# A change to a kernel

A Trainium2 kernel in Tile for eight cores. Each change is traced through the code before it is run; then its result is given, and at the end why.

## The inputs

From the reference program:

~~~python
D_MODEL = 1024
BATCH = 1
SEQ = 256
DEPTH = 2
N_MEM = 256
EPS = 1e-6
NEG = -1e30
NSA_HEAD_DIM = 64
NSA_HEADS = (D_MODEL // 2) // NSA_HEAD_DIM
NSA_KV_GROUPS = 2
NSA_Q_WIDTH = NSA_HEADS * NSA_HEAD_DIM
NSA_KV_WIDTH = NSA_KV_GROUPS * NSA_HEAD_DIM
L_CMP = 32
D_CMP = 16
CMP_HIDDEN = 2 * NSA_HEAD_DIM
L_SLC = 64
N_SLC_SEL = 16
WINDOW = 512
Q_BLOCK = 128
FORCE_BONUS = 1.0e3
SGU_WIDTH = D_MODEL // 4
SGU_GROUPS = 4
SGU_CHUNK = 128
POOL_WIDTH = D_MODEL // 4
POOL_WINDOWS = (2, 4, 8, 16)
N_BRANCH = 3
IN_SPLITS = (NSA_Q_WIDTH, 6 * NSA_KV_WIDTH, 3 * NSA_HEADS, 2 * SGU_WIDTH, POOL_WIDTH, N_BRANCH * D_MODEL)
IN_WIDTH = NSA_Q_WIDTH + 6 * NSA_KV_WIDTH + 3 * NSA_HEADS + 2 * SGU_WIDTH + POOL_WIDTH + N_BRANCH * D_MODEL
XA_HEADS = 4
XA_HEAD_DIM = 128
XA_WIDTH = XA_HEADS * XA_HEAD_DIM
PEER_HEADS = 8
PEER_KEYS = 128
PEER_EXPERTS = PEER_KEYS * PEER_KEYS
PEER_QDIM = 128
PEER_TOPK = 16
PEER_BLOCK = 128
kernel_name = "hybrid_nsa_sgu_pool_peer_block"
~~~

The reference program's inputs, by name, type and shape, before any split over the cores:

~~~text
x: bfloat16 [1, 256, 1024]
mem: bfloat16 [1, 256, 1024]
mix_norm: bfloat16 [2, 1024]
w_in: bfloat16 [2, 1024, 5144]
nsa_q_norm: bfloat16 [2, 64]
nsa_k_norm: bfloat16 [2, 3, 64]
cmp_pe: bfloat16 [2, 2, 32, 64]
cmp_w1: bfloat16 [2, 2, 32, 64, 128]
cmp_w2: bfloat16 [2, 2, 128, 64]
sgu_ln_g: bfloat16 [2, 256]
sgu_ln_b: bfloat16 [2, 256]
sgu_w: bfloat16 [2, 4, 128, 128]
sgu_b: bfloat16 [2, 4, 128]
pool_w: bfloat16 [2, 4, 64, 64]
pool_scale: bfloat16 [2, 256]
lift_a: bfloat16 [2, 512, 1024]
lift_b: bfloat16 [2, 256, 1024]
lift_c: bfloat16 [2, 256, 1024]
w_out: bfloat16 [2, 1024, 1024]
xa_norm: bfloat16 [2, 1024]
mem_norm: bfloat16 [2, 1024]
xa_wq: bfloat16 [2, 1024, 512]
xa_wk: bfloat16 [2, 1024, 512]
xa_wv: bfloat16 [2, 1024, 512]
xa_q_norm: bfloat16 [2, 128]
xa_k_norm: bfloat16 [2, 128]
xa_wo: bfloat16 [2, 512, 1024]
ffn_norm: bfloat16 [2, 1024]
peer_wq: bfloat16 [2, 1024, 1024]
peer_keys1: bfloat16 [2, 128, 64]
peer_keys2: bfloat16 [2, 128, 64]
peer_u: bfloat16 [2, 16384, 1024]
peer_v: bfloat16 [2, 16384, 1024]
~~~

## The kernel

This version passes the check below. Parts that the changes do not touch are left out, as marked.

~~~python
from concourse import bass, mybir
from concourse.kernels.custom_comms.mesh import (
    tile_mesh_allgather_device,
    tile_mesh_alltoall_device,
)
BF = mybir.dt.bfloat16
F16 = mybir.dt.float16
F32 = mybir.dt.float32
U32 = mybir.dt.uint32
A = mybir.ActivationFunctionType
O = mybir.AluOpType
AX = mybir.AxisListType.X
GROUPS = [list(range(8))]
GELU = "gelu_apprx_tanh_and_others"
LNEXP = "natural_log_exp_and_others"
C_GELU = 0.044715
S_GELU = 1.5957691216057308
NEG = -1e30
def input_shard_spec():
    e = (None, ("core_a", "core_b", "hbm"), None)
    return {"peer_u": e, "peer_v": e}
def bc(ap, axis, n):
    ap = ap.unsqueeze(axis)
    shape = list(ap.shape)
    shape[axis] = n
    return ap.to_broadcast(shape)
def kernel(tc, ins, outs):
    nc = tc.nc
    V, S, P, T, Y = nc.vector, nc.scalar, nc.gpsimd, nc.tensor, nc.sync
    pids = {}
    def pid_of(eng):
        if id(eng) not in pids:
            pids[id(eng)] = eng.partition_id()
        return pids[id(eng)]
    with tc.sbuf_pool(name="const", bufs=1) as cp, tc.sbuf_pool(name="wts", bufs=1) as wp, \
            tc.sbuf_pool(name="act", bufs=1) as ap, tc.sbuf_pool(name="wk", bufs=2) as kp, \
            tc.psum_pool(name="ps", bufs=1) as pp:
        def ps(shape, dt=F32, tag="a", bufs=None):
            return pp.tile(shape, dt, name="ps_" + tag, tag=tag, bufs=bufs or {"a": 3, "tr": 2, "s": 3}[tag])
        sp_ = tc.manual_schedule(engines={mybir.EngineType.SP})
        sp_.__enter__()
        xn = ap.tile([128, 2, 1024], BF, name="xn", tag="x4")
        xsrc = ins["x"][0].rearrange("(a p) d -> p a d", p=128)
        Y.dma_start(out=xn[:, 0, :], in_=xsrc[:, 0, :])
        S.dma_start(out=xn[:, 1, :], in_=xsrc[:, 1, :])
        rowsm = cp.tile([16, 128], BF, name="rowsm")
        S.dma_start(out=rowsm[:], in_=ins["mix_norm"].rearrange("l (k p) -> (l k) p", p=128))
        S.preload_act_table_set(LNEXP)
        W = {}
        def load_win(l, after=None):
            big = wp.tile([128, 16384], BF, name="bigA", tag="A32")
            W["bigA"] = big
            w = big[:, 0:8736].rearrange("p (k c) -> p k c", k=8)
            if after is not None:
                P.tensor_copy(w[0:1, 0, 0:1], after)
            src = ins["w_in"][l].rearrange("(k p) c -> p k c", p=128)
            def ld(eng, o, n, col):
                eng.dma_start(out=w[:, :, o:o + n], in_=src[:, :, bass.ds(col, n)])
            r = pid_of(Y)
            g, q2 = r // 4, r // 2
            ld(Y, 0, 64, r * 64)
            ld(Y, 384, 64, g * 64 + (512 + 256))
            ld(Y, 448, 64, g * 64 + (512 + 512))
            ld(Y, 128, 64, g * 64 + 512)
            ld(Y, 256, 64, g * 64 + (512 + 128))
            ld(Y, 512, 64, g * 64 + (512 + 384))
            ld(Y, 576, 64, g * 64 + (512 + 640))
            ld(Y, 640, 3, r * 3 + 1280)
            ld(Y, 644, 256, 1304 + 256)
            ld(Y, 964, 64, q2 * 64 + 1304)
            ld(Y, 1028, 64, q2 * 64 + 1816)
            W["in"] = w
        def dup_win():
            w = W["in"]
            for o in (0, 128, 256):
                P.tensor_copy(w[:, :, o + 64:o + 128], w[:, :, o:o + 64])
        def dup_sgu():
            w = W["in"]
            rp = pid_of(P)
            P.tensor_copy(w[:, :, 900:964], w[:, :, bass.ds((rp // 2) * 64 + 644, 64)])
        def load_merge(l):
            w = wp.tile([128, 8, 384], BF, name="wmg", tag="pqA")
            W["mg"] = w
            r = pid_of(Y)
            src = ins["w_in"][l].rearrange("(k p) c -> p k c", p=128)
            for n in range(3):
                Y.dma_start(out=w[:, :, 128 * n:128 * n + 128], in_=src[:, :, bass.ds(r * 128 + (2072 + 1024 * n), 128)])
# ... lines 88 to 90 left out
        idf = cp.tile([128, 128], F32, name="idf")
        P.memset(idf[:], 1.0)
        P.affine_select(out=idf[:], in_=idf[:], pattern=[[-1, 128]], compare_op=O.is_equal, fill=0.0, base=0, channel_multiplier=1)
        idb = cp.tile([128, 128], BF, name="idb")
        P.memset(idb[:], 1.0)
        P.affine_select(out=idb[:], in_=idb[:], pattern=[[-1, 128]], compare_op=O.is_equal, fill=0.0, base=0, channel_multiplier=1)
        rows = cp.tile([128, 128], BF, name="rows")
        rows2 = cp.tile([64, 128], BF, name="rows2")
        V.memset(rows[:], 0.0)
        S.dma_start(out=rows[68:70, 0:64], in_=ins["nsa_q_norm"][:, :])
        S.dma_start(out=rows[68:70, 64:128], in_=ins["nsa_q_norm"][:, :])
        S.dma_start(out=rows[70:72, :], in_=ins["nsa_k_norm"][:, 1:3, :].rearrange("l a d -> l (a d)"))
        ones = cp.tile([128, 128], F32, name="ones")
        V.memset(ones[:], 1.0)
        eps = cp.tile([128, 1], F32, name="eps")
        V.memset(eps[:], 1e-6)
        one1 = cp.tile([128, 1], F32, name="one1")
# ... lines 108 to 116 left out
        def rstd_from(out, in_, n):
            S.activation(out=out, in_=in_, func=A.Ln, bias=eps[0:out.shape[0], 0:1], scale=1.0 / n)
            return S.activation(out=out, in_=out, func=A.Exp, scale=-0.5)
        H = ap.tile([128, 8, 2, 256], F16, name="H0", tag="H")
        s0 = wp.tile([128, 2048], F32, name="s0", tag="pqB")
        s1_ = wp.tile([128, 2048], F32, name="s1", tag="pqA")
        st = cp.tile([128, 4], F32, name="st")
        junk = s1_[:, 0:1024]
        def warm(n):
            p = ps([128, 4, 128], tag="s")
            for _ in range(n):
                T.matmul(p[:], lhsT=idb[:], rhs=bc(idb[:], 1, 4), start=True, stop=True)
        def x0_stage():
# ... lines 130 to 134 left out
                p = ps([128, 4, 256], BF, tag="tr")
# ... lines 136 to 143 left out
            D = s1_[:, 1024:1280]
# ... lines 145 to 149 left out
            R = s1_[:, 1280:1536]
            V.tensor_copy(R, pr[:])
            for k in range(8):
                hk = s0[:, 256 * k:256 * k + 256]
                V.scalar_tensor_tensor(hk, xT[k // 4][:, k % 4, :], colsm[:, k:k + 1], R, O.mult, O.mult)
                S.activation(out=H[:, k, 0, :], in_=hk, func=A.Copy)
                (V if k % 2 else P).tensor_tensor(H[:, k, 1, :], hk, H[:, k, 0, :], O.subtract)
        bones = cp.tile([128, 128], F32, name="bones")
# ... lines 158 to 160 left out
        onesb = cp.tile([1, 64], BF, name="onesb")
        V.memset(onesb[:], 1.0)
        mneg = cp.tile([128, 128], BF, name="mneg")
        V.memset(mneg[:], 0.0)
        cneg = cp.tile([128, 2, 15], BF, name="cneg")
        V.memset(cneg[:], 0.0)
        cmask = cp.tile([128, 2, 15], F32, name="cmask")
        V.memset(cmask[:], 1.0)
        colsm = cp.tile([128, 16], F32, name="colsm")
# ... lines 170 to 179 left out
        onesB = cp.tile([128, 128], BF, name="onesB")
        P.tensor_copy(onesB[:], ones[:])
        bonesB = cp.tile([128, 128], BF, name="bonesB")
        P.tensor_copy(bonesB[:], bones[:])
        m0_.__exit__(None, None, None)
        idh = cp.tile([128, 128], F16, name="idh")
        iota_i = cp.tile([128, 128], mybir.dt.int32, name="iota_i")
        iob = cp.tile([128, 128], BF, name="iob")
        self_ = cp.tile([128, 32], F32, name="self")
        selh = cp.tile([128, 32], F16, name="selh")
        mblk = cp.tile([128, 4], F32, name="mblk")
        mb16 = cp.tile([128, 4, 16], F16, name="mb16")
        ti = cp.tile([128, 16], mybir.dt.int32, name="ti")
        tpos = cp.tile([128, 16], F32, name="tpos")
        icnt = cp.tile([128, 4, 16], F32, name="icnt")
        iwin = cp.tile([128, 4], F32, name="iwin")
        def late_consts():
            V.tensor_copy(idh[:], idf[:])
            P.iota(iota_i[:], pattern=[[1, 128]], base=0, channel_multiplier=0)
            V.tensor_copy(iob[:], iota_i[:])
            V.tensor_copy(self_[:], idf[:, 0:32])
            for h in range(1, 4):
                V.tensor_tensor(self_[:], self_[:], idf[:, 32 * h:32 * h + 32], O.add)
            V.tensor_copy(selh[:], self_[:])
            V.tensor_reduce(out=mblk[:], in_=idf[:].rearrange("p (h t) -> p h t", h=4), axis=AX, op=O.add)
            V.tensor_copy(mb16[:], bc(mblk[:], 2, 16))
            P.iota(ti[:], pattern=[[1, 16]], base=1, channel_multiplier=0)
# ... lines 207 to 211 left out
        cols = cp.tile([128, 128], F32, name="cols")
        cols2 = cp.tile([128, 64], F32, name="cols2")
        qg = cp.tile([128, 4], F32, name="qg")
        G_MIX, G_XA, G_MEM, G_FFN = 0, 16, 32, 48
        def col(i):
            return cols[:, i:i + 1]
        xo = ap.tile([32, 1024], BF, name="xo", tag="PO")
        P.dma_start(out=xo[:], in_=ins["x"][0, bass.ds(rq * 32, 32), :])
        X = ap.tile([128, 8, 32], F32, name="X")
        def late_cols():
            pt = ps([128, 128], BF, tag="tr")
            T.transpose(pt[:], rows[:], idb[:])
            V.tensor_copy(cols[:], pt[:])
            pt = ps([128, 64], BF, tag="tr")
            T.transpose(pt[:], rows2[:], idb[0:64, 0:64])
            V.tensor_copy(cols2[:], pt[:])
            V.tensor_scalar(qg[:, 0:2], cols[:, 68:70], 0.125, None, O.mult)
            V.tensor_scalar(qg[:, 2:4], cols[:, 64:66], 128 ** -0.5, None, O.mult)
        def x_own():
            p = ps([128, 8, 32], BF, tag="tr")
            for k in range(8):
                T.transpose(p[:, k, :], xo[:, k * 128:k * 128 + 128], idb[0:32, 0:32])
            V.tensor_copy(X[:], p[:])
        pre = {}
        def pin(ins_, after):
            tc.add_manual_dep(ins_.ins, after.ins.name,
                              mybir.DependencyInfo(mybir.DependencyClass.NoSync, mybir.DependencyReason.DATA), reason="order")
        def split(hi, lo, src, tmp_src=None):
            V.tensor_copy(hi, src)
            if lo is not None:
                V.tensor_tensor(lo, src, hi, O.subtract)
        def gelu(out, src_ps, shape, tag):
            p, n = shape
            t = kp.tile([128, 320], F32, name="g_t", tag="g_t")[0:p, 0:n]
            S.activation(out=t, in_=src_ps, func=A.Square)
            V.scalar_tensor_tensor(t, t, 1.0 / C_GELU, src_ps, O.add, O.mult)
            V.tensor_scalar(t, t, -25.0 / C_GELU, None, O.max)
            S.activation(out=t, in_=t, func=A.Exp, scale=-S_GELU * C_GELU)
            S.activation(out=t, in_=t, func=A.Ln, bias=one1[0:p, 0:1])
            S.activation(out=t, in_=t, func=A.Exp, scale=-1.0)
            V.tensor_tensor(out, src_ps, t, O.mult)
        def norm_T(x, gain, hi, lo):
            d = F32 if lo is not None else BF
            sq = kp.tile([128, 8, 32], d, name="n_sq", tag="n_sq", bufs=1)
            S.activation(out=sq[:], in_=x, func=A.Square)
            p = ps([128, 32], tag="s")
            if lo is not None:
                s1 = kp.tile([128, 32], F32, name="n_s1", tag="n_s1", bufs=1)
# ... lines 260 to 264 left out
            xg = kp.tile([128, 8, 32], F32, name="n_xg", tag="n_xg", bufs=1)
            V.tensor_tensor(xg[:], x, bc(gain, 2, 32), O.mult)
            r = kp.tile([128, 32], F32, name="n_r", tag="n_r")
# ... lines 268 to 274 left out
        def load_a(l):
            r = pid_of(Y)
            if l == 0:
                cw = W["bigA"][:, 12288:16384]
            else:
                cw = wp.tile([128, 4096], BF, name="cw", tag="pqB")[:]
            cw = cw.rearrange("p (c a e) -> p c a e", c=2, a=16)
            for c in range(2):
                w1 = ins["cmp_w1"][l, c]
                for b in range(2):
                    Y.dma_start(out=cw[64 * b:64 * b + 64, c], in_=w1[16 * b:16 * b + 16].rearrange("a d e -> d a e"))
            W["cmp1"] = cw
            c2 = wp.tile([128, 2, 64], BF, name="cmp2", tag="cmp2")
            Y.dma_start(out=c2[:], in_=ins["cmp_w2"][l].rearrange("c e d -> e c d"))
            W["cmp2"] = c2
            sw = wp.tile([128, 128], BF, name="sguw", tag="sguw")
            Y.dma_start(out=sw[:], in_=ins["sgu_w"][l, bass.ds(r // 2, 1), :, :].rearrange("a t s -> (a t) s"))
            W["sguw"] = sw
            sb = wp.tile([1, 128], BF, name="sgub", tag="sgub")
            Y.dma_start(out=sb[:], in_=ins["sgu_b"][l, bass.ds(r // 2, 1), :])
            W["sgub"] = sb
            gb = wp.tile([128, 2, 64], BF, name="sgugb", tag="sgugb")
            Y.dma_start(out=gb[:, 0, :], in_=ins["sgu_ln_g"][l, bass.ds((r // 2) * 64, 64)].partition_broadcast(128))
            Y.dma_start(out=gb[:, 1, :], in_=ins["sgu_ln_b"][l, bass.ds((r // 2) * 64, 64)].partition_broadcast(128))
            W["sgugb"] = gb
            pw = wp.tile([128, 64], BF, name="poolw", tag="poolw")
            Y.dma_start(out=pw[64:128, :], in_=ins["pool_w"][l, bass.ds(r // 2, 1), :, :].rearrange("a c d -> (a c) d"))
            W["poolw"] = pw
            la = wp.tile([128, 12, 128], BF, name="lift", tag="lift")
            Y.dma_start(out=la[0:64, 0:8, :], in_=ins["lift_a"][l].rearrange("(h p) c -> p h c", p=64)[:, :, bass.ds(r * 128, 128)])
            Y.dma_start(out=la[0:64, 8:12, :], in_=ins["lift_b"][l].rearrange("(h p) c -> p h c", p=64)[:, :, bass.ds(r * 128, 128)])
            Y.dma_start(out=la[64:128, 0:4, :], in_=ins["lift_c"][l].rearrange("(h p) c -> p h c", p=64)[:, :, bass.ds(r * 128, 128)])
            W["lift"] = la
        def load_b(l, after=None):
            big = wp.tile([128, 16384], BF, name="bigB", tag="B32")
            if after is not None:
                P.tensor_copy(big[0:1, 0:1], after)
            o = 0
            for nm, src, kk, n in (("wo", "w_out", 8, 1024), ("xq", "xa_wq", 8, 512), ("xo", "xa_wo", 4, 1024)):
                t = big[:, o:o + kk * n].rearrange("p (k c) -> p k c", k=kk)
                o += kk * n
                W[nm] = t
                v = ins[src][l].rearrange("(k p) c -> p k c", p=128)
                for k in range(0, kk, 4):
                    Y.dma_start(out=t[:, k:k + 4, :], in_=v[:, k:k + 4, :])
        def load_c(l, half):
            t = wp.tile([128, 4, 1024], BF, name="pq", tag="pqA" if half else "pqB")
            Y.dma_start(out=t[:], in_=ins["peer_wq"][l].rearrange("(k p) c -> p k c", p=128)[:, 4 * half:4 * half + 4, :])
            W["pq", half] = t
            if half:
                kn = wp.tile([128, 128], BF, name="pkn", tag="pkn")
                Y.dma_start(out=kn[:, 0:64], in_=ins["peer_keys1"][l])
                Y.dma_start(out=kn[:, 64:128], in_=ins["peer_keys2"][l])
                W["pkn"] = kn
        KVR = {}
        memT = {}
        def mem_load():
            r = pid_of(Y)
            mn = kp.tile([128, 1024], BF, name="mn", tag="un", bufs=2)
            Y.dma_start(out=mn[:], in_=ins["mem"][0, bass.ds((r % 2) * 128, 128), :])
            memT["mn"] = mn
        def mem_prep():
            mn = memT["mn"]
            ms_ = kp.tile([128, 1024], F32, name="mscr", tag="un", bufs=2)
# ... lines 339 to 342 left out
            m = ap.tile([128, 8, 128], F32, name="memT")
            for k in range(0, 8, 2):
                p = ps([128, 256], tag="tr")
# ... lines 346 to 349 left out
        def kv_load(l):
            r = pid_of(Y)
            wkv = ap.tile([128, 2, 8, 128], BF, name="wkv", tag="h4" if l else "x4")
            memT[l] = wkv
            for i, nm in enumerate(("xa_wk", "xa_wv")):
                Y.dma_start(out=wkv[:, i], in_=ins[nm][l].rearrange("(k p) c -> p k c", p=128)[:, :, bass.ds((r // 2) * 128, 128)])
        def kv_mh(l):
            np_ = 2 if l == 0 else 1
            m = memT["m"]
            mh = ap.tile([128, 8, 2, 128], F16, name="mhT", tag="PO")
            g = bc(cols[:, G_MEM + 8 * l:G_MEM + 8 * l + 8], 2, 128)
            if np_ == 2:
                mg_ = kp.tile([128, 1024], F32, name="mscr", tag="un", bufs=2)
# ... lines 363 to 369 left out
        def kv_prep(l):
            np_ = 2 if l == 0 else 1
            DT = F32 if l == 0 else F16
# ... lines 373 to 383 left out
            kv = ap.tile([128, 2, 128], DT, name="kvp", tag="kvp")
            V.tensor_copy(kv[:, 1, :], pv[:])
            sq = kp.tile([128, 128], F32, name="kv_sq", tag="kv_sq", bufs=1)
# ... lines 387 to 389 left out
            rs = kp.tile([128, 128], F32, name="kv_r", tag="kv_r", bufs=1)
            rstd_from(rs[:], p2[:], 128)
            V.scalar_tensor_tensor(kv[:, 0, :], pk[:], col(66 + l), rs[:], O.mult, O.mult)
            kvr = ap.tile([128, 8, 2, 128], DT, name="kvr", tag="kvr1" if l else "kvr")
# ... lines 394 to 396 left out
        UT = {}
        def u_alloc(l):
            big = wp.tile([128, 16384], BF, name="bigU", tag="A32")
            UT["ut"] = big[:].rearrange("p (a k e) -> p a k e", a=16, k=8)
        UN = {}
        def u_dma(l, b):
            un = kp.tile([128, 2, 1024], BF, name="un", tag="un", bufs=2)
            Y.dma_start(out=un[:], in_=ins["peer_u"][l, b * 256:(b + 1) * 256, :].rearrange("(a p) d -> p a d", p=128))
            UN[b] = un
        def u_block(l, b):
            ut = UT["ut"]
            un = UN[b]
            for j in range(2):
                a = 2 * b + j
                p = ps([128, 8, 128], BF, tag="tr")
                for k in range(8):
                    T.transpose(p[:, k, :], un[:, j, k * 128:(k + 1) * 128], idb[:])
                V.tensor_copy(ut[:, a, 0:4], p[:, 0:4])
                S.activation(out=ut[:, a, 4:8], in_=p[:, 4:8], func=A.Copy)
            if b + 2 < 8:
                u_dma(l, b + 2)
        def load_v(l, after):
            big = wp.tile([128, 16384], BF, name="bigV", tag="B32")
            vt = big[:].rearrange("p (a d) -> p a d", a=16)
            P.tensor_copy(vt[0:1, 0, 0:1], after)
            for a in range(0, 16, 4):
                Y.dma_start(out=vt[:, a:a + 4, :], in_=ins["peer_v"][l, a * 128:(a + 4) * 128, :].rearrange("(a p) d -> p a d", p=128))
            UT["vt"] = vt
        def layer(l, H, X, Hr=None):
# ... lines 426 to 429 left out
            def hmm(out, lhsT, hsrc=None):
                n = 8 * np_
                for i in range(n):
                    k, j = divmod(i, np_)
                    if hsrc is None:
                        rhs = H[:, k, j, :] if l == 0 else Hr[:, :, k, :]
                    else:
                        rhs = hsrc[:, k, j, :]
                    T.matmul(out, lhsT=lhsT(k), rhs=rhs, start=i == 0, stop=i == n - 1)
            def hmm_nat(out, hsrc, lo, hi, rhs):
                n = 8 * np_
                for i in range(n):
                    k, j = divmod(i, np_)
                    T.matmul(out, lhsT=hsrc[:, k, j, lo:hi], rhs=rhs(k), start=i == 0, stop=i == n - 1)
            def headnorm(pz, gain, name):
                sq = kp.tile([128, 256], SQ, name="h_sq", tag="h_sq", bufs=2)
                S.activation(out=sq[:], in_=pz[:], func=A.Square)
                p2 = ps([128, 256], tag="s")
                T.matmul(p2[:], lhsT=BON[:], rhs=sq[:], start=True, stop=True)
                r = kp.tile([128, 256], F32, name="h_r", tag="h_r", bufs=2)
                rstd_from(r[:], p2[:], 64)
                o = ap.tile([128, 256], DT, name=name, tag=name)
                V.scalar_tensor_tensor(o[:], pz[:], gain, r[:], O.mult, O.mult)
                return o
# ... lines 454 to 458 left out
            def first(k):
                for t, o in ((pq, 0), (pk, 384), (prs[0], 128), (prs[1], 256)):
                    for j in range(np_):
                        T.matmul(t[:], lhsT=w[:, k, o:o + 128], rhs=H[:, k, j, :] if l == 0 else Hr[:, :, k, :],
                                 start=k + j == 0, stop=k == 7 and j == np_ - 1)
# ... lines 464 to 471 left out
            OP = ap.tile([128, np_, 384], F16, name="OP", tag="OP")
            P.memset(OP[64:128, :, 256:384], 0.0)
            Hc = ap.tile([128, 8, np_, 128], F16, name="Hc", tag="h4")
            V.tensor_copy(Hc[:], H[:, :, 0:np_, bass.ds((rv % 2) * 128, 128)])
            vsw = ap.tile([128, 2, 2, 64], DT, name="vsw", tag="vsw")
            gat = ap.tile([128, 2, 3], F32, name="gat", tag="gat")
            def nat_v(a):
                pv = ps([128, 131], tag="a")
                hmm_nat(pv[:], H, a * 128, a * 128 + 128, lambda k: w[:, k, 512:643])
                V.tensor_copy(vsw[:, a], pv[:, 0:128].rearrange("p (a b) -> p a b", a=2))
                V.tensor_scalar(gat[:, a, :], pv[:, 128:131], -80.0, None, O.max)
            Xc = []
            for c in range(2):
                raw = kp.tile([128, 256], F32, name="raw", tag="raw", bufs=2)
                S.activation(out=raw[:], in_=prs[c][:], func=A.Copy)
                xc = ap.tile([128, np_, 16, 15], F16, name=f"xc{c}", tag=f"xc{c}")
                xf = kp.tile([128, 16, 15], F32, name="xf", tag="xf", bufs=1)
# ... lines 489 to 503 left out
            for c in range(2):
# ... lines 505 to 509 left out
                hg = kp.tile([128, 15], F32, name="hg", tag="hg")
                gelu(hg[:], ph[:], (128, 15), "c")
                hd = kp.tile([128, 2, 15], F16, name="hd", tag=f"hd{c}")
# ... lines 513 to 516 left out
            vg = ap.tile([128, 320], F32, name="vg", tag="vg")
            gelu(vg[:], pv[:], (128, 320), "v")
            bs = kp.tile([128, 6], F32, name="bs", tag="bs")
            V.bn_stats(out=bs[:], in_=vg[:, 0:256])
            mv = kp.tile([128, 2], F32, name="mv", tag="mv")
            V.bn_aggr(out=mv[:], in_=bs[:])
            rl = kp.tile([128, 1], F32, name="rl", tag="rl")
            rstd_from(rl[:], mv[:, 1:2], 1)
            vn = kp.tile([128, 64], F32, name="vn", tag="vn")
# ... lines 526 to 528 left out
            vh = kp.tile([128, 2, 64], F16, name="vh", tag="vh")
            split(vh[:, 0], vh[:, 1] if np_ == 2 else None, vn[:])
            PT = [ap.tile([128, 384], DT, name=f"pt{b}", tag=f"pt{b}") for b in range(2)]
            PE_ = {}
            def score(b, a):
# ... lines 534 to 538 left out
                m = kp.tile([128, 3], F32, name="sm", tag="sm", bufs=4)
                V.tensor_reduce(out=m[:, 0:1], in_=pS[:, 0:nk], axis=AX, op=O.max, negate=True)
                pe_ = kp.tile([128, 256], DT, name="pe_", tag="pe_", bufs=3)
# ... lines 542 to 545 left out
            def trans(b):
                pt = ps([128, 384], DT, tag="tr")
                for a in range(2):
                    for k in range(a + 1):
                        o = a * 128 if k == 0 else 256
                        T.transpose(pt[:, o:o + 128], PE_[b, a][:, k * 128:k * 128 + 128], ident[:])
                if b == 0:
                    S.activation(out=PT[b][:], in_=pt[:], func=A.Copy)
                else:
                    V.tensor_copy(PT[b][:], pt[:])
# ... lines 556 to 559 left out
            G3 = ap.tile([128, 3, 256], F32, name="G3", tag="G3")
            def gate(n):
                pg = ps([128, 256], tag="a")
                hmm(pg[:], lambda k: W["mg"][:, k, 128 * n:128 * n + 128])
                V.tensor_scalar(G3[:, n, :], pg[:], -40.0, None, O.max)
# ... lines 565 to 570 left out
            vc = kp.tile([15, 64], DT, name="vc", tag="vc", bufs=1)
# ... lines 572 to 575 left out
            sq = kp.tile([64, 15], F32, name="c_sq", tag="c_sq")
# ... lines 577 to 579 left out
            rc = kp.tile([64, 15], F32, name="c_r", tag="c_r")
            rstd_from(rc[:], p2[:], 64)
            kc = kp.tile([64, 15], DT, name="kc", tag="kc")
# ... lines 583 to 585 left out
            ug = kp.tile([64, 128], F32, name="ug", tag="ug", bufs=1)
# ... lines 587 to 591 left out
            mc = kp.tile([128, 2], F32, name="mc", tag="mc")
            V.tensor_reduce(out=mc[:], in_=pcs[:], axis=AX, op=O.max)
            ce = kp.tile([128, 2, 15], F32, name="ce", tag="ce")
# ... lines 595 to 601 left out
            cw_ = kp.tile([128, 2, 15], DT, name="cw_", tag="cw_")
# ... lines 603 to 610 left out
            wsum = ap.tile([128, 5, 256], F32, name="wsum", tag="scr12")
# ... lines 612 to 619 left out
            dsel = kp.tile([128, 256], F32, name="dsel", tag="dsel", bufs=1)
# ... lines 621 to 625 left out
            dh = kp.tile([128, 2, 256], F16, name="dh", tag="dh", bufs=1)
            split(dh[hi, 0], dh[hi, 1] if np_ == 2 else None, dsel[hi])
            pt = ps([128, 128], BF, tag="tr")
            T.transpose(pt[:], W["sguw"][:], idb[:])
            swT = kp.tile([128, 128], BF, name="swT", tag="swT", bufs=1)
# ... lines 631 to 633 left out
            ptc = ps([15, 256], DT, tag="tr")
            for a in range(2):
                T.transpose(ptc[:, a * 128:a * 128 + 128], cw_[:, a, :], ident[:])
            PTc = kp.tile([15, 256], DT, name="PTc", tag="PTc", bufs=1)
# ... lines 638 to 655 left out
            OA = ap.tile([128, 8, np_, 384], F16, name="OA", tag="scr12")
            tile_mesh_allgather_device(tc, OA[:].rearrange("p r j f -> p r (j f)"), OP[:].rearrange("p j f -> p (j f)"),
                                       "R p f -> S p R f", replica_groups=GROUPS)
            def sig(n0, n1):
                g = G3[:, n0:n1, :]
                S.activation(out=g, in_=g, func=A.Exp, scale=-1.0)
                S.activation(out=g, in_=g, func=A.Ln, bias=one1[:, 0:1])
                S.activation(out=g, in_=g, func=A.Exp, scale=-1.0)
# ... lines 664 to 676 left out
            ms = kp.tile([128, 256], F32, name="ms", tag="ms", bufs=1)
            mt = kp.tile([128, 256], F32, name="mt", tag="mt", bufs=1)
# ... lines 679 to 697 left out
            MP = ap.tile([128, 8, np_, 32], F16, name="MP", tag="MP")
            m3 = ms[:].rearrange("p (r t) -> p r t", r=8)
            split(MP[:, :, 0, :], MP[:, :, 1, :] if np_ == 2 else None, m3)
            MR = ap.tile([128, 8, np_, 32], F16, name="MR", tag="MR")
# ... lines 702 to 707 left out
            def proj(wt, nk, src):
                po = ps([128, 8, 32], tag="s")
                n = nk * np_
                for dc in range(8):
                    for i in range(n):
                        k, j = divmod(i, np_)
                        T.matmul(po[:, dc, :], lhsT=wt[:, k, dc * 128:dc * 128 + 128], rhs=src(k, j), start=i == 0, stop=i == n - 1)
                V.tensor_tensor(X[:], X[:], po[:], O.add)
            proj(W["wo"], 8, lambda k, j: MR[:, k, j, :])
            hx = kp.tile([128, 2, 8, 32], F16, name="hx", tag="hx", bufs=1)
# ... lines 718 to 726 left out
            sq = kp.tile([128, 128], SQ, name="xq_sq", tag="kv_sq", bufs=1)
# ... lines 728 to 730 left out
            rx = kp.tile([128, 128], F32, name="xq_r", tag="kv_r", bufs=1)
            rstd_from(rx[:], p2[:], 128)
            xq = kp.tile([128, 128], DT, name="xqn", tag="xqn", bufs=1)
# ... lines 734 to 737 left out
            for h in range(4):
                for m in range(2):
                    T.matmul(pS[32 * h:32 * h + 32, m * 128:m * 128 + 128], lhsT=xq[:, 32 * h:32 * h + 32], rhs=kvr[:, 2 * h + m, 0, :],
                             start=True, stop=True)
            m = kp.tile([128, 3], F32, name="xm", tag="sm", bufs=4)
            V.tensor_reduce(out=m[:, 0:1], in_=pS[:], axis=AX, op=O.max, negate=True)
            pe_ = kp.tile([128, 256], DT, name="xpe", tag="pe_", bufs=3)
            S.activation(out=pe_[:], in_=pS[:], func=A.Exp, bias=m[:, 0:1], accum_out=m[:, 1:2])
            V.reciprocal(m[:, 2:3], m[:, 1:2])
            V.tensor_scalar(pe_[:], pe_[:], m[:, 2:3], None, O.mult)
            u_block(l, 5)
            pt = ps([128, 2, 128], DT, tag="tr")
            for a in range(2):
                T.transpose(pt[:, a, :], pe_[:, a * 128:a * 128 + 128], ident[:])
            xpt = kp.tile([128, 2, 128], DT, name="xpt", tag="xpt", bufs=1)
            V.tensor_copy(xpt[:], pt[:])
            u_block(l, 6)
            pt = ps([128, 128], BF, tag="tr")
            T.transpose(pt[:], W["pkn"][:], idb[:])
            kT = kp.tile([128, 128], DT, name="kT", tag="kT", bufs=1)
            S.activation(out=kT[:], in_=pt[:], func=A.Copy)
            po = ps([128, 4, 32], tag="s")
            for h in range(4):
                for a in range(2):
                    T.matmul(po[:, h, :], lhsT=kvr[:, 2 * h + a, 1, :], rhs=xpt[:, a, h * 32:h * 32 + 32], start=a == 0, stop=a == 1)
            xoh = kp.tile([128, 2, 4, 32], F16, name="xoh", tag="xoh", bufs=1)
            split(xoh[:, 0], xoh[:, 1] if np_ == 2 else None, po[:])
            proj(W["xo"], 4, lambda k, j: xoh[:, j, k, :])
            hf = kp.tile([128, 2, 8, 32], F16, name="hf", tag="hf", bufs=1)
            last_r = norm_T(X[:], cols[:, G_FFN + 8 * l:G_FFN + 8 * l + 8], hf[:, 0], hf[:, 1] if np_ == 2 else None)
            HF = ap.tile([128, 8, 8, 32], F16, name="HF", tag="h4")
            tile_mesh_allgather_device(tc, HF[:].rearrange("p r k t -> p r (k t)"), hf[:, 0].rearrange("p k t -> p (k t)"),
                                       "R p f -> S p R f", replica_groups=GROUPS)
            u_block(l, 7)
            load_v(l, HF[0:1, 0, 0, 0:1])
# ... lines 773 to 776 left out
            if l == 0:
                load_a(1)
                load_merge(1)
# ... lines 780 to 785 left out
            q = kp.tile([128, 256], DT, name="rq", tag="rq", bufs=1)
            V.tensor_copy(q[:, 0:128], pq[:, 0:4, :].rearrange("p a b -> p (a b)"))
            S.activation(out=q[:, 128:256], in_=pq[:, 4:8, :].rearrange("p a b -> p (a b)"), func=A.Copy)
            S12 = ap.tile([128, 2, 2, 128], F32, name="S12", tag="S12")
            for b in range(2):
                p_ = ps([128, 2, 128], tag="s")
                sl = slice(64 * b, 64 * b + 64)
                for hh in range(2):
                    T.matmul(p_[:, hh, :], lhsT=q[sl, hh * 128:hh * 128 + 128], rhs=kT[sl, :], start=True, stop=True)
                if b == 0:
                    V.tensor_copy(S12[:, :, b, :], p_[:])
                else:
                    S.activation(out=S12[:, :, b, :], in_=p_[:], func=A.Copy)
            V12 = kp.tile([128, 2, 2, 16], F32, name="V12", tag="V12")
            I12 = kp.tile([128, 2, 2, 16], U32, name="I12", tag="I12")
            def top16(vals, idxs, data, tmp):
                V.max(out=vals[:, 0:8], in_=data)
                V.max_index(out=idxs[:, 0:8], in_max=vals[:, 0:8], in_values=data)
                V.match_replace(out=tmp, in_to_replace=vals[:, 0:8], in_values=data, imm_value=-3e38)
                V.max(out=vals[:, 8:16], in_=tmp)
                V.max_index(out=idxs[:, 8:16], in_max=vals[:, 8:16], in_values=tmp)
            for b in range(2):
                for hh in range(2):
                    tmp = kp.tile([128, 128], F32, name="tk", tag="tk2", bufs=1)
                    top16(V12[:, hh, b], I12[:, hh, b], S12[:, hh, b, :], tmp[:])
            I12f = kp.tile([128, 2, 2, 16], BF, name="I12f", tag="I12f")
            V.tensor_copy(I12f[:], I12[:])
            cv = kp.tile([128, 2, 16], F32, name="cv", tag="cv")
            ci = kp.tile([128, 2, 16], U32, name="ci", tag="ci")
            for hh in range(2):
                cand = kp.tile([128, 112], F32, name="cand", tag="cand", bufs=1)
                v1, v2 = V12[:, hh, 0], V12[:, hh, 1]
                V.tensor_tensor(cand[:, 0:64].rearrange("p (a b) -> p a b", b=16), bc(v1[:, 0:4], 2, 16), bc(v2, 1, 4), O.add)
                V.tensor_tensor(cand[:, 64:112].rearrange("p (a b) -> p a b", b=4), bc(v1[:, 4:16], 2, 4), bc(v2[:, 0:4], 1, 12), O.add)
                tmp = kp.tile([128, 128], F32, name="tk2", tag="tk2", bufs=1)
                top16(cv[:, hh], ci[:, hh], cand[:], tmp[:, 0:112])
            wv = kp.tile([128, 2, 16], F32, name="wv", tag="wv")
            V.tensor_tensor(wv[:], cv[:], cv[:, :, 0:1].to_broadcast([128, 2, 16]), O.subtract)
            Dall = kp.tile([128, 3, 2, 16], F16, name="Dall", tag="Dall", bufs=1)
            rk = kp.tile([128, 4, 2, 16], U32, name="rk", tag="rk", bufs=1)
            rkf = kp.tile([128, 2, 2, 16], F32, name="rkf", tag="rkf", bufs=1)
            V.tensor_scalar(rk[:, 0], ci[:], 4, None, O.logical_shift_right)
            V.tensor_scalar(rk[:, 1], ci[:], 2, None, O.logical_shift_right)
            V.scalar_tensor_tensor(rkf[:, 0], rk[:, 1], -12.0, rk[:, 0], O.add, O.max)
            def eq_of(b):
                eq = kp.tile([128, 2, 16, 16], BF, name="eq", tag="eq", bufs=2)
                V.tensor_tensor(eq[:], bc(rkf[:, b], 3, 16), bc(bc(iob[:, 0:16], 1, 16), 1, 2), O.is_equal)
                return eq
            eq0 = eq_of(0)
            P.tensor_tensor(eq0[:], eq0[:], bc(I12f[:, :, 0, :], 2, 16), O.mult)
            V.tensor_scalar(rk[:, 2], ci[:], 12, None, O.bitwise_and)
            V.tensor_scalar(rk[:, 3], ci[:], 3, None, O.bitwise_and)
            V.scalar_tensor_tensor(rkf[:, 1], ci[:], 64.0, rk[:, 2], O.is_lt, O.mult)
            V.tensor_tensor(rkf[:, 1], rkf[:, 1], rk[:, 3], O.add)
            eq1 = eq_of(1)
            V.tensor_tensor(eq1[:], eq1[:], bc(I12f[:, :, 1, :], 2, 16), O.mult)
            with nc.allow_low_precision("small integers"):
                V.tensor_reduce(out=Dall[:, 1], in_=eq1[:], axis=AX, op=O.add)
                V.tensor_reduce(out=Dall[:, 0], in_=eq0[:], axis=AX, op=O.add)
            ut, vt = UT["ut"], UT["vt"]
            act = ap.tile([128, 16, 256], F16, name="act", tag="scr12")
            def scores(a):
                nonlocal gl
                pu = ps([128, 2, 256], tag="a")
                for j in range(2):
                    for k in range(8):
                        T.matmul(pu[:, j, :], lhsT=ut[:, a + j, k, :], rhs=HF[:, :, k, :], start=k == 0, stop=k == 7)
                gi = S.activation(out=act[:, a:a + 2, :], in_=pu[:], func=A.Gelu_apprx_tanh)
                pin(gi, gl)
                gl = gi
            for a in range(0, 10, 2):
                scores(a)
# ... lines 858 to 863 left out
            ws = kp.tile([128, 2], F32, name="ws", tag="ws")
            V.tensor_reduce(out=ws[:], in_=wv[:], axis=AX, op=O.add)
            V.reciprocal(ws[:], ws[:])
            V.tensor_tensor(Dall[:, 2], wv[:], bc(ws[:], 2, 16), O.mult)
            Db = kp.tile([128, 6, 4, 16], F16, name="Db", tag="Db", bufs=1)
            V.tensor_tensor(Db[:], bc(Dall[:].rearrange("p q h k -> p (q h) k"), 2, 4), bc(mb16[:], 1, 6), O.mult)
            AB = kp.tile([128, 3, 32], F32, name="AB", tag="AB", bufs=1)
            for hh in range(2):
                pr = ps([128, 3, 32], tag="s")
                sl = slice(64 * hh, 64 * hh + 64)
                for q3 in range(3):
                    T.matmul(pr[sl, q3, :], lhsT=Db[:, q3 * 2 + hh].rearrange("p a b -> p (a b)"), rhs=selh[:], start=True, stop=True)
                if hh:
                    S.activation(out=AB[sl], in_=pr[sl], func=A.Copy)
                else:
                    V.tensor_copy(AB[sl], pr[sl])
            nB = kp.tile([128, 2, 32], F32, name="nB", tag="nB", bufs=1)
# ... lines 881 to 884 left out
            Gt = ap.tile([128, 2, 8, 16, 16], F16, name="Gt", tag="kvr")
            GR = ap.tile([128, 2, 8, 16, 16], F16, name="GR", tag="H")
            av = act[:].rearrange("p a (r t) -> p a r t", r=8)
            def weigh(h2):
                tk = slice(16 * h2, 16 * h2 + 16)
                for a in range(0, 16, 4):
                    x_ = av[:, a:a + 4, :, tk]
                    V.tensor_tensor(x_, x_, GR[:, h2, :, a:a + 4, :].rearrange("p r a t -> p a r t"), O.mult)
            lastcp = None
            for t4 in range(0, 32, 4):
                hf2 = t4 // 16
                pg = ps([128, 4, 128], tag="s")
                for t in range(t4, t4 + 4):
                    oa = kp.tile([128, 128], F16, name="oa", tag="oa", bufs=4)
                    ob = kp.tile([128, 128], F16, name="ob", tag="ob", bufs=6)
                    At, Bt, Wt = AB[:, 0, t:t + 1], AB[:, 1, t:t + 1], AB[:, 2, t:t + 1]
                    if t % 4 == 1 or t % 8 == 7:
                        P.tensor_scalar(ob[:], iob[:], Bt, Wt, O.is_equal, O.mult)
                        V.tensor_scalar(oa[:], iob[:], At, None, O.is_equal)
                    elif t % 4 == 2:
                        S.activation(out=ob[:], in_=iob[:], func=A.Abs, bias=nB[:, 0, t:t + 1])
                        S.activation(out=ob[:], in_=ob[:], func=A.Relu, bias=Wt, scale=nB[:, 1, t:t + 1])
                        V.tensor_scalar(oa[:], iob[:], At, None, O.is_equal)
                    else:
                        V.tensor_scalar(oa[:], iob[:], At, None, O.is_equal)
                        V.tensor_scalar(ob[:], iob[:], Bt, Wt, O.is_equal, O.mult)
                    T.matmul(pg[:, t - t4, :], lhsT=ob[:], rhs=oa[:], start=True, stop=True)
                lastcp = S.activation(out=Gt[:, hf2].rearrange("p r a t -> p t (r a)")[:, t4 % 16:t4 % 16 + 4, :], in_=pg[:], func=A.Copy)
                if t4 % 16 == 12:
                    tile_mesh_alltoall_device(tc, GR[:, hf2].rearrange("p r a t -> p r (a t)"), Gt[:, hf2].rearrange("p r a t -> p r (a t)"),
                                              replica_groups=GROUPS)
                if t4 == 24:
                    weigh(0)
# ... lines 918 to 921 left out
            if l == 0:
                load_win(1, GR[0:1, 1, 0, 0, 0:1])
                dup_win()
                dup_sgu()
            PO = ap.tile([128, 2, 8, 8, 16], F16, name="PO", tag="PO")
            PR = ap.tile([128, 2, 8, 8, 16], F16, name="PR", tag="x4")
            for h2 in range(2):
                tk = slice(16 * h2, 16 * h2 + 16)
                if h2:
                    weigh(1)
                for dc in range(0, 8, 2):
                    pv = ps([128, 2, 128], tag="a")
                    for j in range(2):
                        for a in range(16):
                            T.matmul(pv[:, j, :], lhsT=vt[:, a, (dc + j) * 128:(dc + j) * 128 + 128], rhs=av[:, a, :, tk], start=a == 0, stop=a == 15)
                    o = PO[:, h2, :, dc:dc + 2, :].rearrange("p r k t -> p k r t")
                    i_ = pv[:].rearrange("p k (r t) -> p k r t", r=8)
                    if dc % 4:
                        S.activation(out=o, in_=i_, func=A.Copy)
                    else:
                        V.tensor_copy(o, i_)
                tile_mesh_alltoall_device(tc, PR[:, h2].rearrange("p r k t -> p r (k t)"), PO[:, h2].rearrange("p r k t -> p r (k t)"),
                                          replica_groups=GROUPS)
            for h2 in range(2):
                pf = ps([128, 128], tag="s")
                for r in range(8):
                    T.matmul(pf[:], lhsT=idh[:], rhs=PR[:, h2, r].rearrange("p k t -> p (k t)"), start=r == 0, stop=r == 7)
                xs = X[:, :, 16 * h2:16 * h2 + 16]
                V.tensor_tensor(xs, xs, pf[:].rearrange("p (k t) -> p k t", k=8), O.add)
        load_a(0)
        mem_load()
        kv_load(0)
        load_merge(0)
        load_b(0)
        load_c(0, 0)
        layer(0, H, X)
        hm = kp.tile([128, 8, 32], F16, name="hm", tag="hm", bufs=1)
        norm_T(X[:], colsm[:, 8:16], hm[:], None, )
        H1r = ap.tile([128, 8, 8, 32], F16, name="H1r", tag="PO")
        tile_mesh_allgather_device(tc, H1r[:].rearrange("p r k t -> p r (k t)"), hm[:].rearrange("p k t -> p (k t)"),
                                   "R p f -> S p R f", replica_groups=GROUPS)
        H1 = ap.tile([128, 8, 1, 256], F16, name="H1", tag="H")
        for k in range(0, 8, 2):
# ... lines 965 to 969 left out
        y = ap.tile([32, 1024], BF, name="y", tag="h4")
        for a in range(2):
            pf = ps([32, 512], tag="a")
            for k in range(4):
                T.transpose(pf[:, k * 128:k * 128 + 128], X[:, 4 * a + k, :], idf[:])
            if a == 0:
                V.tensor_copy(y[:, 0:512], pf[:])
            else:
                S.activation(out=y[:, 512:1024], in_=pf[:], func=A.Copy)
        big = wp.tile([128, 16384], BF, name="bigY", tag="A32")
        Yr = big[0:32, 0:8192].rearrange("p (r d) -> p r d", r=8)
        tile_mesh_allgather_device(tc, Yr, y[:], "R p f -> S p R f", replica_groups=GROUPS)
        Y.dma_start(out=outs[0][0].rearrange("(r t) d -> t r d", r=8), in_=Yr)
~~~

## The check

Each version is built for the chip and then run in the instruction-level simulator with its race detector on. The run must end, and the outputs must be finite and agree with the reference within bounds. A version can fail by a data race, a semaphore race, a deadlock, NaN or inf, wrong values, a read of memory that it has not written, or a refusal by the build. The simulator fills memory that was never written with NaN and refuses most reads of bytes that still belong to an earlier tile. Tile gives a tile its slot at its first write; tiles of one tag take their slots in the order in which the code first writes them, while other ready work may be reordered; a deadlock over slots is found when the kernel is built.

## Change 1, to the kernel above

~~~diff
--- before.py
+++ after.py
@@ -188,6 +188,7 @@
         self_ = cp.tile([128, 32], F32, name="self")
         selh = cp.tile([128, 32], F16, name="selh")
         mblk = cp.tile([128, 4], F32, name="mblk")
+        sel16 = cp.tile([128, 16], F16, name="sel16")
         mb16 = cp.tile([128, 4, 16], F16, name="mb16")
         ti = cp.tile([128, 16], mybir.dt.int32, name="ti")
         tpos = cp.tile([128, 16], F32, name="tpos")
@@ -202,6 +203,8 @@
                 V.tensor_tensor(self_[:], self_[:], idf[:, 32 * h:32 * h + 32], O.add)
             V.tensor_copy(selh[:], self_[:])
             V.tensor_reduce(out=mblk[:], in_=idf[:].rearrange("p (h t) -> p h t", h=4), axis=AX, op=O.add)
+            with nc.allow_low_precision("zeros and ones"):
+                V.tensor_reduce(out=sel16[:], in_=idf[:].rearrange("p (r t) -> p t r", t=16), axis=AX, op=O.add)
             V.tensor_copy(mb16[:], bc(mblk[:], 2, 16))
             P.iota(ti[:], pattern=[[1, 16]], base=1, channel_multiplier=0)
             V.tensor_copy(tpos[:], ti[:])
@@ -776,7 +779,6 @@
             pqw = [W["pq", 0], W["pq", 1]]
             if l == 0:
                 load_a(1)
-                load_merge(1)
             pq = ps([128, 8, 32], tag="s")
             n = 8 * np_
             for h in range(8):
@@ -882,6 +884,15 @@
             P.tensor_scalar(nB[:, 1], AB[:, 2, :], -1.0, None, O.mult)
             for a in range(10, 16, 2):
                 scores(a)
+            if l == 1:
+                Xh = kp.tile([128, 8, 32], F16, name="Xh", tag="hm", bufs=1)
+                V.tensor_copy(Xh[:], X[:])
+                pY = [ps([48, 512], tag="tr") for _ in range(2)]
+                for h2 in range(2):
+                    for k in range(8):
+                        o = 128 * (k % 4)
+                        T.matmul(pY[k // 4][32 * h2:32 * h2 + 16, o:o + 128], lhsT=Xh[:, k, 16 * h2:16 * h2 + 16], rhs=idh[:],
+                                 start=True, stop=False)
             Gt = ap.tile([128, 2, 8, 16, 16], F16, name="Gt", tag="kvr")
             GR = ap.tile([128, 2, 8, 16, 16], F16, name="GR", tag="H")
             av = act[:].rearrange("p a (r t) -> p a r t", r=8)
@@ -895,18 +906,18 @@
                 hf2 = t4 // 16
                 pg = ps([128, 4, 128], tag="s")
                 for t in range(t4, t4 + 4):
-                    oa = kp.tile([128, 128], F16, name="oa", tag="oa", bufs=4)
-                    ob = kp.tile([128, 128], F16, name="ob", tag="ob", bufs=6)
+                    oa = kp.tile([128, 128], F16, name="oa", tag="oa", bufs=6)
                     At, Bt, Wt = AB[:, 0, t:t + 1], AB[:, 1, t:t + 1], AB[:, 2, t:t + 1]
+                    V.tensor_scalar(oa[:], iob[:], At, None, O.is_equal)
                     if t % 4 == 1 or t % 8 == 7:
+                        ob = kp.tile([128, 128], F16, name="obp", tag="obp", bufs=3)
                         P.tensor_scalar(ob[:], iob[:], Bt, Wt, O.is_equal, O.mult)
-                        V.tensor_scalar(oa[:], iob[:], At, None, O.is_equal)
-                    elif t % 4 == 2:
+                    elif t % 4 == 2 and t % 16 != 14:
+                        ob = kp.tile([128, 128], F16, name="oba", tag="oba", bufs=3)
                         S.activation(out=ob[:], in_=iob[:], func=A.Abs, bias=nB[:, 0, t:t + 1])
                         S.activation(out=ob[:], in_=ob[:], func=A.Relu, bias=Wt, scale=nB[:, 1, t:t + 1])
-                        V.tensor_scalar(oa[:], iob[:], At, None, O.is_equal)
                     else:
-                        V.tensor_scalar(oa[:], iob[:], At, None, O.is_equal)
+                        ob = kp.tile([128, 128], F16, name="ob", tag="ob", bufs=3)
                         V.tensor_scalar(ob[:], iob[:], Bt, Wt, O.is_equal, O.mult)
                     T.matmul(pg[:, t - t4, :], lhsT=ob[:], rhs=oa[:], start=True, stop=True)
                 lastcp = S.activation(out=Gt[:, hf2].rearrange("p r a t -> p t (r a)")[:, t4 % 16:t4 % 16 + 4, :], in_=pg[:], func=A.Copy)
@@ -921,33 +932,38 @@
                 pin(ld, lastcp)
             if l == 0:
                 load_win(1, GR[0:1, 1, 0, 0, 0:1])
+                load_merge(1)
                 dup_win()
                 dup_sgu()
-            PO = ap.tile([128, 2, 8, 8, 16], F16, name="PO", tag="PO")
-            PR = ap.tile([128, 2, 8, 8, 16], F16, name="PR", tag="x4")
+            PO = ap.tile([128, 2, 1024], F16, name="PO", tag="PO")
+            PR = ap.tile([128, 2, 1024], F16, name="PR", tag="x4")
             for h2 in range(2):
                 tk = slice(16 * h2, 16 * h2 + 16)
                 if h2:
                     weigh(1)
-                for dc in range(0, 8, 2):
-                    pv = ps([128, 2, 128], tag="a")
-                    for j in range(2):
-                        for a in range(16):
-                            T.matmul(pv[:, j, :], lhsT=vt[:, a, (dc + j) * 128:(dc + j) * 128 + 128], rhs=av[:, a, :, tk], start=a == 0, stop=a == 15)
-                    o = PO[:, h2, :, dc:dc + 2, :].rearrange("p r k t -> p k r t")
-                    i_ = pv[:].rearrange("p k (r t) -> p k r t", r=8)
-                    if dc % 4:
-                        S.activation(out=o, in_=i_, func=A.Copy)
-                    else:
-                        V.tensor_copy(o, i_)
-                tile_mesh_alltoall_device(tc, PR[:, h2].rearrange("p r k t -> p r (k t)"), PO[:, h2].rearrange("p r k t -> p r (k t)"),
-                                          replica_groups=GROUPS)
+                for c in range(2):
+                    pv = ps([128, 512], tag="a")
+                    for a in range(16):
+                        T.matmul(pv[:], lhsT=av[:, a, :, tk], rhs=vt[:, a, 512 * c:512 * c + 512], start=a == 0, stop=a == 15)
+                    S.activation(out=PO[:, h2, 512 * c:512 * c + 256], in_=pv[:, 0:256], func=A.Copy)
+                    V.tensor_copy(PO[:, h2, 512 * c + 256:512 * c + 512], pv[:, 256:512])
+                tile_mesh_alltoall_device(tc, PR[:, h2], PO[:, h2], "R (S t) d -> S (R t) d", {"t": 16}, replica_groups=GROUPS)
             for h2 in range(2):
-                pf = ps([128, 128], tag="s")
-                for r in range(8):
-                    T.matmul(pf[:], lhsT=idh[:], rhs=PR[:, h2, r].rearrange("p k t -> p (k t)"), start=r == 0, stop=r == 7)
-                xs = X[:, :, 16 * h2:16 * h2 + 16]
-                V.tensor_tensor(xs, xs, pf[:].rearrange("p (k t) -> p k t", k=8), O.add)
+                if l == 0:
+                    pf = ps([128, 8, 16], tag="s")
+                    for k in range(8):
+                        T.matmul(pf[:, k, :], lhsT=PR[:, h2, 128 * k:128 * k + 128], rhs=sel16[:], start=True, stop=True)
+                    xs = X[:, :, 16 * h2:16 * h2 + 16]
+                    V.tensor_tensor(xs, xs, pf[:], O.add)
+                else:
+                    yt = kp.tile([16, 1024], BF, name="yt", tag="un", bufs=2)
+                    for c in range(2):
+                        T.matmul(pY[c][32 * h2:32 * h2 + 16, :], lhsT=sel16[:], rhs=PR[:, h2, 512 * c:512 * c + 512], start=False, stop=True)
+                    S.activation(out=yt[:, 0:512], in_=pY[0][32 * h2:32 * h2 + 16, :], func=A.Copy)
+                    V.tensor_copy(yt[:, 512:1024], pY[1][32 * h2:32 * h2 + 16, :])
+                    Yr = ap.tile([128, 1024], BF, name="Yr", tag=("OP", "MR")[h2])
+                    tile_mesh_allgather_device(tc, Yr[:], yt[:], "R t d -> S (R t) d", replica_groups=GROUPS)
+                    Y.dma_start(out=outs[0][0].rearrange("(r h t) d -> h r t d", r=8, h=2)[h2], in_=Yr[:])
         load_a(0)
         mem_load()
         kv_load(0)
@@ -967,16 +983,3 @@
         load_c(1, 0)
         layer(1, H1, X, H1r)
         sp_.__exit__(None, None, None)
-        y = ap.tile([32, 1024], BF, name="y", tag="h4")
-        for a in range(2):
-            pf = ps([32, 512], tag="a")
-            for k in range(4):
-                T.transpose(pf[:, k * 128:k * 128 + 128], X[:, 4 * a + k, :], idf[:])
-            if a == 0:
-                V.tensor_copy(y[:, 0:512], pf[:])
-            else:
-                S.activation(out=y[:, 512:1024], in_=pf[:], func=A.Copy)
-        big = wp.tile([128, 16384], BF, name="bigY", tag="A32")
-        Yr = big[0:32, 0:8192].rearrange("p (r d) -> p r d", r=8)
-        tile_mesh_allgather_device(tc, Yr, y[:], "R p f -> S p R f", replica_groups=GROUPS)
-        Y.dma_start(out=outs[0][0].rearrange("(r t) d -> t r d", r=8), in_=Yr)
~~~

### Trace

1. The hunks, in order.
 - `sel16` is a new [128,16] F16 constant, reduced from `idf` in `late_consts`.
 - `load_merge(1)` (tag pqA) moves from before the query matmuls to after `load_win(1, ...)`.
 - Layer 1 gains `Xh` (tag hm) and two `pY` PSUM tiles (tag tr, [48,512] F32), written by 16 matmuls.
 - One-hot tiles: `oa` goes from 4 to 6 buffers, and `ob` splits into tags obp, oba and ob with 3 each. Token 14 of each 16 goes to Vector.
 - `PO` and `PR` become [128,2,1024] with tokens on partitions. The alltoall gets a pattern.
 - The reduction over cores uses `sel16`. Layer 1 adds into `pY`, copies to `yt` (tag un), gathers into `Yr` (tags OP, MR) and stores.
 - The old output tail goes.

2. `sel16`: `idf[:].rearrange("p (r t) -> p t r", t=16)` has shape [128,16,8], reduced over r. Partition p gets 1 at t = p % 16 and 0 elsewhere, which F16 holds exactly. The low-precision guard covers it. `idf` is built much earlier; the call site of `late_consts` is left out, but `selh` and `mb16` come from the same function and are read before `sel16`.

3. `load_merge(1)`: does it wait on something behind it? `wmg` in pqA needs the layer-0 `W["pq", 1]` released, and its readers are the pq matmuls, all written earlier. On the SP queue it now follows the `load_win(1)` loads, which need `ut` free, that is, the `scores` matmuls. Those matmuls do not need SP's later work. `W["mg"]` is set to the new tile before layer 1's `gate` reads it, and layer 0's gate came earlier. No cycle appears.

4. One-hots: for t = 0..3 the kinds are ob, obp, oba, ob; t = 7 is obp; t = 14 is ob. Each `ob` is named in its own branch before the matmul reads it, and `oa` is written on Vector before each branch. At t = 31 the test `t % 8 == 7` picks obp. Tag slots are released by the matmul that reads them. Growth is 5 tiles of 256 B, 1280 B; the pool total cannot be formed from the printed lines.

5. `PO` contents: the lhsT `av[:, a, :, tk]` has 8 x 16 = 128 columns in (r t) order, and the rhs is 512 columns of `vt`. The output is [128,512] F32, exactly one bank, accumulated over a = 0..15 with `start=a == 0`: one group per bank. Row 16r+t is core r's token. Scalar reads columns 0:256 and Vector reads 256:512 of one bank; the Trainium skill's PSUM page says such reads collide if simultaneous, but Tile orders same-bank accesses of two engines within a tensor. The collective's pattern "R (S t) d -> S (R t) d" matches this layout; the helper's body is not shown.

6. Layer-0 reduction: `pf[:, k, :]` = PR^T @ sel16 gives, for channel block k and token t, the sum over the rows (R t) with that t, 8 cores. Every matmul is `start=True, stop=True` on its own columns and nothing accumulates later, so clearing the bits of the neighbours loses no data. X receives the same [128,8,16] layout.

7. Slots for `pY`: tag tr has 2 buffers, and both stay held until the end. Is a later tr tile needed in layer 1? The printed code after this point uses tags s and a only, and the removed tail used a. `pqA`, `u_block` and the transposes are all earlier. No slot wait is visible.

8. Now the `pY` seed. `Xh[:, k, 16h2:16h2+16]` is [128,16] and `idh` is [128,128], so the output is a transposed [16,128] block at partitions 32·h2, legal quadrant starts 0 and 32. The flags are `start=True, stop=False` for every k. Does each start leave the earlier blocks open for accumulation? Run h2 = 0, bank `pY[0]`:
 - k=0: bits of bank × quadrant 0 cleared, columns 0:128 written, their bits set.
 - k=1: the same bank and quadrant are cleared again, so the bits of 0:128 go clear (data stays); 128:256 set.
 - k=2: only 256:384 set.
 - k=3: only 384:512 set.
 The Trainium skill's PSUM page states that the clear covers the whole 2 KiB bank on each quadrant written, and that a matmul without the flag overwrites where the bit is clear. `pY[1]` goes the same way for k = 4..7, and h2 = 1 repeats it in quadrant 1, independently.

9. The later matmul: `T.matmul(pY[c][32 * h2:32 * h2 + 16, :], lhsT=sel16[:], rhs=PR[...], start=False, stop=True)` covers all 512 columns. Columns 384:512 have set bits and add: X + PEER. Columns 0:384 have clear bits and are overwritten with the PEER sum alone. Does any line put X back? After it come `S.activation(out=yt[:, 0:512], ...)` and `V.tensor_copy(yt[:, 512:1024], ...)`, plain copies. X's layer-1 update is gone under `l == 1`. So the residual stream is missing from output channels 0:384 and 512:896 of every token: 6 of 8 blocks. On a chip the values stay finite.

10. Can issue order rescue it? All 16 seeds are TensorE work. For any order of the four seeds in one bank × quadrant, only the last one's columns keep their bits, so three blocks of four are lost on every schedule.

11. Remaining places. `yt` in tag un is 2048 B of a 4096 B slot, and every byte of its 16 rows is written before the gather. `Yr` in OP grows that tag from 1536 to 2048 B, and in MR from 1024 to 2048 B. Layer 1's `OP` and `MR` have had their readers by then. The store's rows r·32 + h2·16 + t match the token order; its destination is [8,16,1024] against `Yr` [128,1024], equal in elements and order, and whether the builder accepts the unequal ranks is not decided by a printed line. `Xh` reuses hm, whose gather read is upstream of layer 1.

12. Weighing: the repeated start in the seed is certain on every schedule and drops X from three quarters of the channels, far beyond rounding. The unequal ranks in the store are only an open point about the builder, and no race or cycle was found. The forecast is a run that ends with finite but wrong output.

Verdict before the run: it gives wrong values (chance of passing: 5 in 100).

### Result

The version was refused by the build.

~~~text
AssertionError: matmul: the stationary operand (lhsT) lowers to [[4096, 128], [32, 8], [1, 16]], which must be a [K, M] pattern with exactly one free dimension (got 3 dims including the partition dim); slice or rearrange lhsT so its free dims merge (the compiler back end: "RHS AP can only have one free dimension")
~~~

## Trying a fix

The build refuses a stationary operand lowering to [[4096, 128], [32, 8], [1, 16]]. That is `lhsT=av[:, a, :, tk]`: `act` has 16 x 256 = 4096 elements per partition, `r` steps 32 over 8 cores and `tk` takes 16 tokens. A block is 16 long but the step is 32, so the two free dims cannot merge. The slice was legal as the old `rhs`; the change made it `lhsT`. A repair must keep each half's 128 (r t) columns contiguous. Storing `act` as half, a, (r t) does this at the Gelu write, without another tile; `weigh` follows. Separately, steps 8 to 10 hold: each `start=True` seed clears its bank's bits in that quadrant, so only k % 4 == 0 may start.

~~~diff
--- before.py
+++ after.py
@@ -846,5 +846,5 @@
                 V.tensor_reduce(out=Dall[:, 0], in_=eq0[:], axis=AX, op=O.add)
             ut, vt = UT["ut"], UT["vt"]
-            act = ap.tile([128, 16, 256], F16, name="act", tag="scr12")
+            act = ap.tile([128, 2, 16, 128], F16, name="act", tag="scr12")
             def scores(a):
                 nonlocal gl
@@ -853,5 +853,6 @@
                     for k in range(8):
                         T.matmul(pu[:, j, :], lhsT=ut[:, a + j, k, :], rhs=HF[:, :, k, :], start=k == 0, stop=k == 7)
-                gi = S.activation(out=act[:, a:a + 2, :], in_=pu[:], func=A.Gelu_apprx_tanh)
+                gi = S.activation(out=act[:].rearrange("p h a (r t) -> p (a r) h t", r=8)[:, 8 * a:8 * a + 16],
+                                  in_=pu[:].rearrange("p a (r h t) -> p (a r) h t", r=8, h=2), func=A.Gelu_apprx_tanh)
                 pin(gi, gl)
                 gl = gi
@@ -893,12 +894,11 @@
                         o = 128 * (k % 4)
                         T.matmul(pY[k // 4][32 * h2:32 * h2 + 16, o:o + 128], lhsT=Xh[:, k, 16 * h2:16 * h2 + 16], rhs=idh[:],
-                                 start=True, stop=False)
+                                 start=k % 4 == 0, stop=False)
             Gt = ap.tile([128, 2, 8, 16, 16], F16, name="Gt", tag="kvr")
             GR = ap.tile([128, 2, 8, 16, 16], F16, name="GR", tag="H")
-            av = act[:].rearrange("p a (r t) -> p a r t", r=8)
+            av = act[:].rearrange("p h a (r t) -> p h a r t", r=8)
             def weigh(h2):
-                tk = slice(16 * h2, 16 * h2 + 16)
                 for a in range(0, 16, 4):
-                    x_ = av[:, a:a + 4, :, tk]
+                    x_ = av[:, h2, a:a + 4]
                     V.tensor_tensor(x_, x_, GR[:, h2, :, a:a + 4, :].rearrange("p r a t -> p a r t"), O.mult)
             lastcp = None
@@ -939,5 +939,4 @@
             PR = ap.tile([128, 2, 1024], F16, name="PR", tag="x4")
             for h2 in range(2):
-                tk = slice(16 * h2, 16 * h2 + 16)
                 if h2:
                     weigh(1)
@@ -945,5 +944,5 @@
                     pv = ps([128, 512], tag="a")
                     for a in range(16):
-                        T.matmul(pv[:], lhsT=av[:, a, :, tk], rhs=vt[:, a, 512 * c:512 * c + 512], start=a == 0, stop=a == 15)
+                        T.matmul(pv[:], lhsT=act[:, h2, a, :], rhs=vt[:, a, 512 * c:512 * c + 512], start=a == 0, stop=a == 15)
                     S.activation(out=PO[:, h2, 512 * c:512 * c + 256], in_=pv[:, 0:256], func=A.Copy)
                     V.tensor_copy(PO[:, h2, 512 * c + 256:512 * c + 512], pv[:, 256:512])
~~~

Each `lhsT` is now one run of 128 elements, and `act` keeps 8192 bytes. The Gelu write merges a and r at step 16, leaving three free dims, as the old `PO` copy had. The seeds depend on first-issued k % 4 == 0 staying first. Remaining risks are the store's unequal ranks, the collective patterns, the grown space total, and any left-out line using `act`. The printed arithmetic closes both faults, but the build had not reached these later lines. Chance of passing: 66 in 100.

The patched version was refused by the build.

~~~text
ValueError: Not enough space for pool "wk" with 49.5 kb per partition, max_allocated=0 in MemoryType.SB. There was 48.03125 kb per partition left
Pool allocated at kernel.py:36
~~~

### A second try, on top of the first

The run shows the first fault gone: the build passes the `lhsT` refusal and now meets a space fault it hid. Pool `wk` needs 49.5 kb with 48.03125 kb left, 1504 B short. The change adds 1280 B of one-hot tiles to `wk`, and `Yr` raises tags OP and MR in `act` from 1536 and 1024 to 2048 B each, 1536 B. Tags S12 (2048 B) and h4 (4096 B) already hold such a tile; the old tail used h4, and `S12` is last read by `top16`. Moving `Yr` there returns 1536 B, 32 B more than needed, and keeps every new one-hot buffer. The store's unequal ranks, left open in step 11, are closed too: eight plain [16,1024] copies put rows 16r onward at 32r + 16·h2.

~~~diff
--- before.py
+++ after.py
@@ -961,7 +961,8 @@
                     S.activation(out=yt[:, 0:512], in_=pY[0][32 * h2:32 * h2 + 16, :], func=A.Copy)
                     V.tensor_copy(yt[:, 512:1024], pY[1][32 * h2:32 * h2 + 16, :])
-                    Yr = ap.tile([128, 1024], BF, name="Yr", tag=("OP", "MR")[h2])
+                    Yr = ap.tile([128, 1024], BF, name="Yr", tag=("S12", "h4")[h2])
                     tile_mesh_allgather_device(tc, Yr[:], yt[:], "R t d -> S (R t) d", replica_groups=GROUPS)
-                    Y.dma_start(out=outs[0][0].rearrange("(r h t) d -> h r t d", r=8, h=2)[h2], in_=Yr[:])
+                    for r in range(8):
+                        Y.dma_start(out=outs[0][0][32 * r + 16 * h2:32 * r + 16 * h2 + 16, :], in_=Yr[16 * r:16 * r + 16, :])
         load_a(0)
         mem_load()
~~~

The returned 1536 B leave 49.53125 kb for the 49.5 kb of `wk`, so the pool fits if no left-out tile or padding changes the count. `S12` and `HF` have had their layer-1 readers before `Yr` is first written, so no slot cycle shows. The eight stores cover each output row once. What remains is the hidden handling of the collective patterns, the order of the seeds, and races not reached yet. Chance of passing: 70 in 100.

The patched version passed the check.

The run confirms that the 1536 B suffice and the patched version passes; it was not run on a chip. The patch cures both build faults and keeps the change's aims. It gives up the single store per half for eight. No run tested the seed flags or these stores alone. The 1536 and 1024 B for tags OP and MR rest on `np_`, whose line is left out. Taking back the new one-hot buffers could free at most their 1280 B, less than the missing 1504 B, so it would not have sufficed alone. The first try said that a repair must keep the 128 columns of a half contiguous. That is stricter than the rule: one constant step over the 128 columns is enough, and the contiguous layout is one way to get it.

## Why change 1 failed

The deciding rule comes from the build's message: the stationary operand may have one free dimension after its dims merge. Two dims merge only if the outer step equals the inner step times the inner count. Before the change these lines were protected because the split slice stood on the moving side, as `rhs`.

The second run adds another rule: slots of one tag are sized to its largest tile, so `Yr` enlarged two smaller tags in `act`. That left less for `wk`, which had grown as well.

On a chip. The build refuses this version, so no program exists and nothing reaches a chip.

The trace in hindsight. Step 5 went wrong. It wrote that "the lhsT `av[:, a, :, tk]` has 8 x 16 = 128 columns in (r t) order" and counted columns without forming their steps. The printed `act` shape, the `r=8` split and the 16-wide `tk` show them, and the diff shows the slice moving from `rhs` to `lhsT`.

Steps 4 and 11 recorded the growth in the one-hot tiles and in tags OP and MR, and step 4 said that the total could not be formed. The growth did decide the second run, yet step 12 did not weigh it.

Steps 8 to 10 hold for a chip: there `start=True` on every k of the `pY` seed would lose X in three blocks of four. The build stopped first, so that outcome was not run. The patched version uses `start=k % 4 == 0`.

Step 12 forecast a run that ends with wrong output, which needed a build that accepts the kernel. The patched version replaces the store with the unequal ranks, left open in step 11, with plain copies.

To carry over. When a change moves a sliced tensor from `rhs` to `lhsT`, write out its [step, count] pairs and check that the free dims merge into one; a correct column count is not enough. When it also adds buffers or puts a larger tile in a smaller tag, count the growth as a risk of its own.
